# A change to a kernel

A Trainium2 kernel in raw Bass. Each change is traced through the code before it is run; then its result is given, and at the end why.

## The inputs

From the reference program:

~~~python
D_MODEL = 1024
BATCH = 1
SEQ = 1024
DEPTH = 1
DEC_BATCH = 8
DEC_SEQ = 1
PAST_LEN = 8192
PAGE_SIZE = 128
CONV_DIM = D_MODEL // 2
CONV_GROUPS = 8
CONV_WIDTH = 3
N_HEADS = 8
V_HEAD_DIM = (D_MODEL - CONV_DIM) // N_HEADS
QK_NOPE_DIM = 64
QK_ROPE_DIM = 32
Q_RANK = 384
KV_RANK = 256
MIX_DIM = CONV_DIM + N_HEADS * V_HEAD_DIM
IN_DIM = 3 * CONV_DIM + Q_RANK + KV_RANK + QK_ROPE_DIM
D_FF = -(-8 * D_MODEL // 768) * 256
ROPE_THETA = 10000.0
Q_BLOCK = 128
LN_EPS = 1e-5
RMS_EPS = 1e-6
ALPHA = (2 * DEPTH) ** 0.25
BETA = (8 * DEPTH) ** -0.25
SM_SCALE = (QK_NOPE_DIM + QK_ROPE_DIM) ** -0.5
NEG_INF = -1e30
kernel_name = 'hymba_conv_mla_deepnorm_adaln_step'
_drawn_inputs = setup_inputs
def setup_inputs(seed: int = 0) -> dict:
    key = jax.random.key(seed)
    ks = jax.random.split(key, 26)
    f32 = jnp.float32
    n_pages = PAST_LEN // PAGE_SIZE
    n_phys = (5 * DEC_BATCH * n_pages) // 4
    def nrm(k, shape, s):
        return jax.random.normal(k, shape, f32) * s
    page_table = jax.random.permutation(ks[5], n_phys)[:DEC_BATCH * n_pages].reshape(DEC_BATCH, n_pages).astype(jnp.int32)
    return {
        'x_prompt': nrm(ks[0], (BATCH, SEQ, D_MODEL), 1.0),
        'x_sample': nrm(ks[1], (DEC_BATCH, DEC_SEQ, D_MODEL), 1.0),
        'cache_latent': nrm(ks[2], (DEPTH, n_phys, PAGE_SIZE, KV_RANK), 1.0),
        'cache_k_rope': nrm(ks[3], (DEPTH, n_phys, PAGE_SIZE, QK_ROPE_DIM), 1.0),
        'state_conv': nrm(ks[4], (DEPTH, DEC_BATCH, CONV_WIDTH - 1, CONV_DIM), 1.0),
        'page_table': page_table,
        'c_prompt': nrm(ks[6], (BATCH, D_MODEL), 1.0),
        'c_sample': nrm(ks[7], (DEC_BATCH, D_MODEL), 1.0),
        'w_ada': nrm(ks[8], (DEPTH, D_MODEL, 6 * D_MODEL), 0.1 * D_MODEL ** -0.5),
        'b_ada': nrm(ks[9], (DEPTH, 6 * D_MODEL), 0.01),
        'w_in': nrm(ks[10], (DEPTH, D_MODEL, IN_DIM), D_MODEL ** -0.5),
        'conv_w': nrm(ks[11], (DEPTH, CONV_WIDTH, CONV_DIM), CONV_WIDTH ** -0.5),
        'g_q': 1.0 + nrm(ks[12], (DEPTH, Q_RANK), 0.02),
        'g_kv': 1.0 + nrm(ks[13], (DEPTH, KV_RANK), 0.02),
        'w_uq': nrm(ks[14], (DEPTH, Q_RANK, N_HEADS, QK_NOPE_DIM + QK_ROPE_DIM), Q_RANK ** -0.5),
        'w_uk': nrm(ks[15], (DEPTH, KV_RANK, N_HEADS, QK_NOPE_DIM), KV_RANK ** -0.5),
        'w_uv': nrm(ks[16], (DEPTH, KV_RANK, N_HEADS, V_HEAD_DIM), KV_RANK ** -0.5),
        'w_o': nrm(ks[17], (DEPTH, MIX_DIM, D_MODEL), BETA * MIX_DIM ** -0.5),
        'ln1_g': 1.0 + nrm(ks[18], (DEPTH, D_MODEL), 0.02),
        'ln1_b': nrm(ks[19], (DEPTH, D_MODEL), 0.01),
        'w_gate': nrm(ks[20], (DEPTH, D_MODEL, D_FF), D_MODEL ** -0.5),
        'w_up': nrm(ks[21], (DEPTH, D_MODEL, D_FF), D_MODEL ** -0.5),
        'w_down': nrm(ks[22], (DEPTH, D_FF, D_MODEL), BETA * D_FF ** -0.5),
        'ln2_g': 1.0 + nrm(ks[23], (DEPTH, D_MODEL), 0.02),
        'ln2_b': nrm(ks[24], (DEPTH, D_MODEL), 0.01),
    }
def setup_inputs(seed=0):
    import zlib
    import numpy as np
    out = dict(_drawn_inputs(seed))
    spreads = {}
    factors = {'cache_latent': 8.0,
     'cache_k_rope': 8.0,
     'g_q': 8.0,
     'g_kv': 2.703,
     'ln1_g': 2.79,
     'ln1_b': 5.432,
     'ln2_g': 2.904,
     'ln2_b': 5.696}
    for name, (base, spread) in spreads.items():
        noise = np.random.default_rng([zlib.crc32(name.encode()), seed]).standard_normal(out[name].shape)
        drawn = base * np.exp(spread * noise) if base else spread * noise
        out[name] = __import__('jax').numpy.asarray(drawn.astype(out[name].dtype))
    for name, factor in factors.items():
        out[name] = (out[name] * factor).astype(out[name].dtype)
    return out
~~~

## The kernel

This version passes the check below. Parts that the changes do not touch are left out, as marked.

~~~python
from contextlib import ExitStack
import concourse.bass as bass
from concourse import mybir
F32 = mybir.dt.float32
F32R = mybir.dt.float32r
I32 = mybir.dt.int32
U32 = mybir.dt.uint32
ALU = mybir.AluOpType
ACT = mybir.ActivationFunctionType
AX_X = mybir.AxisListType.X
P = 128
D = 1024
KD = D // P
SEQ = 1024
NS = 8
TT = SEQ + NS
CONV = 512
KC = CONV // P
H = 8
NOPE, ROPE, HD, VD = 64, 32, 96, 64
# ... lines 21 to 28 left out
SM = float(HD) ** -0.5
LN_EPS, RMS_EPS = 1e-5, 1e-6
CH = [(0, 384), (384, 384), (768, TT - 768)]
NEG = -1e30
class Order:
    def __init__(self, eng, sem, base=0):
        self.eng, self.sem, self.base, self.n = eng, sem, base, 0
# ... lines 36 to 50 left out
        self.ps = ctx.enter_context(nc.psum_tensor("ps", [P, 8, 512], F32))
        self.ident = self.sb("ident", [P, P])
        self.modT = self.sb("modT", [P, 6 * KD, NS + 1])
        self.attn_sT = self.sb("attn_sT", [P, KC, NS])
    def sb(self, name, shape, dt=F32):
        return self.ctx.enter_context(self.nc.sbuf_tensor(name, shape, dt))
    def sem(self, name):
        self.stage_sems.append(self.nc.alloc_semaphore(name=name))
        return self.stage_sems[-1]
# ... lines 60 to 68 left out
        def sb(name, shape, dt=F32):
            return scope.enter_context(nc.sbuf_tensor(name, shape, dt))
        sem = core.sem
        ps, ident, modT = core.ps, core.ident, core.modT
# ... lines 73 to 115 left out
        V = {n: i + 1 for i, n in enumerate(["bxT", "cT", "wukT", "uT", "mean", "cqn", "lat", "kr",
                                             "cqT", "latT", "q", "qT"])}
# ... lines 118 to 187 left out
                def turn(n):
                    pe.wait_ge(row_out, n + 1)
                    wait(pe, mod_out, n)
                    for m in range(4):
                        last = pe.transpose(ps[:, 0, m * 9:m * 9 + 9], mod_row[:, n % 2, m * P:(m + 1) * P], ident[0:9, 0:9])
                    last.then_inc(ada_turned, 1)
# ... lines 194 to 247 left out
                    order.mark(dve.tensor_scalar(S["row"][part, :], S["row"][part, :], -32 * j, None, ALU.add))
# ... lines 249 to 344 left out
def phase_decode(core, io, S):
    nc = core.nc
    with ExitStack() as scope:
        def sb(name, shape, dt=F32):
            return scope.enter_context(nc.sbuf_tensor(name, shape, dt))
        sem = core.sem
        ps, ident = core.ps, core.ident
# ... lines 352 to 362 left out
        mx = sb("mx", [64, 1])
        mrow = sb("mrow", [1, 64])
        mh = sb("mh", [1, H])
        negm = sb("negm", [64, 1])
# ... lines 367 to 369 left out
        PT, PK, PSC, PO, PM = (0, 2), 4, 5, 6, 7
        lat_in = [sem(f"lat_in{j}") for j in range(RAW)]
        kr_in = [sem(f"kr_in{j}") for j in range(RAW)]
        idx_set, kr_split, transposed, scored = sem("idx_set"), sem("kr_split"), sem("transposed"), sem("scored")
        nat_hi, nat_lo, lt_hi, lt_lo, krT_out = sem("nat_hi"), sem("nat_lo"), sem("lt_hi"), sem("lt_lo"), sem("krT_out")
        z_set, s_copied, s_added, mx_out = sem("z_set"), sem("s_copied"), sem("s_added"), sem("mx_out")
        m_turned, m_row, m_spread, negm_out = sem("m_turned"), sem("m_row"), sem("m_spread"), sem("negm_out")
        exp_out, p_turned, pT_hi, pT_lo = sem("exp_out"), sem("p_turned"), sem("pT_hi"), sem("pT_lo")
        weighed, o_out = sem("weighed"), sem("o_out")
# ... lines 379 to 442 left out
                def weigh(i, t):
                    m, c = i * 16 + t, t % NCH
                    g = (i * 16 + t - t % 8) // 8 if isinstance(i, int) else i * 2 + t // 8
                    if t % 8 == 0:
                        pe.wait_ge(pT_lo, g + 1)
                        wait(pe, o_out, g)
                    pe.wait_ge(nat_lo, m + 1)
                    for tok in range(4):
                        for hl in range(2):
                            last = pe.matmul(ps[0:16, PO, 0:KVR + 2],
                                             pT[:, (t // 8) % 2, tok, t % 8].rearrange("p a h -> p (a h)"),
                                             nat[:, hl, c, tok, :], start=t % 8 == 0 and tok == 0 and hl == 0,
                                             stop=t % 8 == 7 and tok == 3 and hl == 1)
                    last.then_inc(weighed, 1)
# ... lines 457 to 617 left out
class DecodeJoin:
    def __init__(self, core, scope, S):
        def sb(name, shape, dt=F32):
            return scope.enter_context(core.nc.sbuf_tensor(name, shape, dt))
# ... lines 622 to 628 left out
        self.rows_in, self.top_out, self.e_out, self.normed, self.turned, self.oT_out, self.valued, self.done = (
            core.lasting_sem("join_" + n) for n in ("rows_in", "top", "e", "normed", "turned", "oT", "valued", "done"))
# ... lines 631 to 636 left out
        self.den = sb("den", [NS * H, 1])
# ... lines 638 to 646 left out
    def weigh(self, dve):
        order = Order(dve, self.order)
        m_all, m_top, e_all, fin = self.m_all, self.m_top, self.e_all, self.fin
        dve.wait_ge(self.rows_in, 16 * self.fetches)
        order.mark(dve.tensor_copy(m_all[:, 0:2], self.rows[:, :, 0, KVR + 2]))
        order.then(dve.tensor_copy(m_all[:, 2:3], self.s_rows[:]))
        order.then(dve.reduce_max(m_top[:], m_all[:], AX_X))
        order.mark(dve.tensor_tensor(self.half[:], self.rows[:, :, 0, 0:KVR + 1], self.rows[:, :, 1, 0:KVR + 1], ALU.add))
        dve.tensor_scalar(m_top[:], m_top[:], -1.0, None, ALU.mult).then_inc(self.top_out, 1)
        dve.wait_ge(self.e_out, 1)
        order.mark(dve.tensor_scalar(fin[:, 0:KVR], self.lat_rows[:], e_all[:, 2:3], None, ALU.mult))
        order.then(dve.tensor_copy(fin[:, KVR:KVR + 1], e_all[:, 2:3]))
        order.then(dve.scalar_tensor_tensor(fin[:], self.half[:, 0], e_all[:, 0:1], fin[:], ALU.mult, ALU.add))
        order.then(dve.scalar_tensor_tensor(fin[:], self.half[:, 1], e_all[:, 1:2], fin[:], ALU.mult, ALU.add))
        order.then(dve.reciprocal(self.den[:], fin[:, KVR:KVR + 1]))
        dve.tensor_scalar(fin[:, 0:KVR], fin[:, 0:KVR], self.den[:], None, ALU.mult).then_inc(self.normed, 1)
    def exp(self, act):
        act.wait_ge(self.top_out, 1)
        act.activation(self.e_all[:], self.m_all[:], ACT.Exp, bias=self.m_top[:]).then_inc(self.e_out, 1)
    def turn(self, pe, bank):
        pe.wait_ge(self.normed, 1)
        for k in range(KV):
            last = pe.transpose(self.core.ps[:, bank, k * 64:(k + 1) * 64], self.fin[:, k * P:(k + 1) * P],
                                self.core.ident[0:64, 0:64])
        last.then_inc(self.turned, 1)
# ... lines 672 to 686 left out
def split_passes(left, right, k=None):
    return ((left[0], right[0]), (left[0], right[1]), (left[1], right[0]))
def phase_modulate_x(core, io, M):
    nc = core.nc
    ps, ident, modT, U = core.ps, core.ident, core.modT, M["U"]
    sem = core.sem
    with ExitStack() as scope:
        def sb(name, shape, dt=F32):
            return scope.enter_context(nc.sbuf_tensor(name, shape, dt))
# ... lines 696 to 701 left out
        turned, u_hi, u_32, u_lo, wn_hi, wn_lo = (sem(n) for n in ("xa_turned", "u_hi", "u_32", "u_lo", "wn_hi", "wn_lo"))
# ... lines 703 to 705 left out
        units = [(g, k) for g in range(4) for k in range(KD)]
        with nc.Block() as block:
# ... lines 708 to 733 left out
            def _(act):
                for n, (g, k) in enumerate(units):
                    act.wait_ge(turned, n + 1)
                    act.activation(U[:, 0, k, g * 256:(g + 1) * 256], ps[:, n % 4, 0:256], ACT.Identity,
                                   bias=modT[:, k, NS:NS + 1], scale=modT[:, KD + k, NS:NS + 1]).then_inc(u_hi, 1)
# ... lines 739 to 743 left out
            def _(dve):
# ... lines 745 to 751 left out
                for n, (g, k) in enumerate(units):
# ... lines 753 to 756 left out
                    at = U[:, :, k, g * 256:(g + 1) * 256]
# ... lines 758 to 763 left out
def phase_low_rank(core, io, M):
    nc = core.nc
    ps, ident, U = core.ps, core.ident, M["U"]
    sem = core.sem
    NT = SEQ // P
    with ExitStack() as scope:
        def sb(name, shape, dt=F32):
            return scope.enter_context(nc.sbuf_tensor(name, shape, dt))
# ... lines 772 to 784 left out
        turned, t_hi, t_lo, shifted, order_s, st_turned = (sem(n) for n in (
# ... lines 786 to 793 left out
        with nc.Block() as block:
# ... lines 795 to 811 left out
            def _(pe):
# ... lines 813 to 817 left out
                def turn(t):
                    pe.wait_ge(normed, t + 1)
                    wait(pe, t_lo, t - 1)
                    if t == 1:
                        pe.wait_ge(join.done, 2)
                    if t == 0:
                        pe.wait_ge(order_s, 2)
                    b = 4 + 2 * (t % 2)
                    for k in range(KQ):
                        pe.transpose(ps[:, b, k * P:(k + 1) * P], cn[:, t % 2, k * P:(k + 1) * P], ident[:])
                    for k in range(KV):
                        pe.transpose(ps[:, b + 1, k * P:(k + 1) * P], cn[:, t % 2, QR + k * P:QR + (k + 1) * P], ident[:])
                    pe.transpose(ps[0:ROPE, b + 1, 256:384], cn[:, t % 2, QR + KVR:], ident[:]).then_inc(turned, 1)
# ... lines 831 to 850 left out
            def _(act):
                def hi(t):
                    act.wait_ge(turned, t + 1)
                    b = 4 + 2 * (t % 2)
                    tok = slice(t * P, (t + 1) * P)
                    act.activation(cqT[:, 0, :, tok], ps[:, b, 0:QR].rearrange("p (k n) -> p k n", n=P), ACT.Copy)
                    act.activation(latT[:, 0, :, tok], ps[:, b + 1, 0:KVR].rearrange("p (k n) -> p k n", n=P), ACT.Copy).then_inc(t_hi, 1)
                join.exp(act)
                for t in range(NT):
# ... lines 860 to 862 left out
                    act.activation(sq[:], ps[:, b, 0:QR], ACT.Square, accum_out=stat[:, t % 2, 0:1]).then_inc(sq1, 1)
                    act.wait_ge(sq1, t + 1)
                    act.activation(sq[:, 0:KVR], ps[:, b + 1, 0:KVR], ACT.Square, accum_out=stat[:, t % 2, 1:2]).then_inc(squared, 1)
# ... lines 866 to 871 left out
            def _(dve):
# ... lines 873 to 876 left out
                def lo(t):
                    dve.wait_ge(t_hi, t + 1)
                    b = 4 + 2 * (t % 2)
                    tok = slice(t * P, (t + 1) * P)
                    order.mark(dve.tensor_copy(krT[ROPE * 2:ROPE * 3, 0, tok], ps[0:ROPE, b + 1, 256:384]))
                    order.mark(dve.tensor_tensor(cqT[:, 1, :, tok], ps[:, b, 0:QR].rearrange("p (k n) -> p k n", n=P),
                                                 cqT[:, 0, :, tok].bitcast(F32), ALU.subtract))
                    order.then(dve.tensor_tensor(latT[:, 1, :, tok], ps[:, b + 1, 0:KVR].rearrange("p (k n) -> p k n", n=P),
                                                 latT[:, 0, :, tok].bitcast(F32), ALU.subtract))
                    dve.tensor_tensor(krT[ROPE * 2:ROPE * 3, 1, tok], ps[0:ROPE, b + 1, 256:384],
                                      krT[ROPE * 2:ROPE * 3, 0, tok].bitcast(F32), ALU.subtract).then_inc(t_lo, 1)
                dve.wait_ge(small_in, 80)
                join.weigh(dve)
                for t in range(NT):
# ... lines 891 to 894 left out
                    dve.tensor_scalar(st[:, 3:4], st[:, 1:2], 1.0 / KVR, RMS_EPS, ALU.mult, ALU.add).then_inc(mean, 1)
                    order.mark(dve.tensor_copy(kin[:], ps[:, b + 1, KVR:KVR + ROPE]))
                    if t >= 2:
                        dve.wait_ge(turned, t - 1)
# ... lines 899 to 919 left out
                dve.wait_ge(t_lo, NT)
def phase_conv(core, io, M):
    nc = core.nc
    ps, U, Mc = core.ps, M["U"], M["Mc"]
    sem = core.sem
    HALF = KD // 2
    with ExitStack() as scope:
        def sb(name, shape, dt=F32):
            return scope.enter_context(nc.sbuf_tensor(name, shape, dt))
# ... lines 929 to 932 left out
        o32 = sb("conv_o", [P, 2, 384])
# ... lines 934 to 946 left out
        with nc.Block() as block:
# ... lines 948 to 967 left out
            def split_hi(act, j):
# ... lines 969 to 971 left out
                act.activation(whl[:, n % 2, 0, f * HALF:(f + 1) * HALF], raw[:, f], ACT.Copy).then_inc(w_hi, 1)
            def split_lo(dve, j):
                n, f = halves[j]
                dve.wait_ge(w_hi, j + 1)
                at = whl[:, n % 2, :, f * HALF:(f + 1) * HALF]
                dve.tensor_tensor(at[:, 1], raw[:, f], at[:, 0].bitcast(F32), ALU.subtract).then_inc(w_lo, 1)
            @block.scalar
            def _(act):
                split_hi(act, 0)
                split_hi(act, 1)
                for n in range(3 * KC):
# ... lines 983 to 985 left out
                    if n % 3 == 0:
                        for c, (t0, tn) in enumerate(CH):
# ... lines 988 to 990 left out
                            act.activation(hy[:, t0:t0 + tn], ps[:, u % 6, 0:tn], ACT.Copy).then_inc(read, 1)
                    if n % 3 == 2:
                        for c, (t0, tn) in enumerate(CH):
                            v = 3 * (n // 3) + c
                            act.wait_ge(gated, v + 1)
                            act.activation(Mc[:, 0, n // 3, t0:t0 + tn], o32[:, v % 2, 0:tn], ACT.Copy).then_inc(o_hi, 1)
            @block.vector
            def _(dve):
# ... lines 999 to 1002 left out
                for n in range(3 * KC):
# ... lines 1004 to 1021 left out
                    if n % 3 == 2:
                        for c, (t0, tn) in enumerate(CH):
# ... lines 1024 to 1030 left out
                            dve.tensor_tensor(Mc[:, 1, k, t0:t0 + tn], o32[:, v % 2, 0:tn],
                                              Mc[:, 0, k, t0:t0 + tn].bitcast(F32), ALU.subtract).then_inc(o_lo, 1)
                dve.wait_ge(o_lo, 3 * KC)
def phase_prompt_attention(core, io, M):
    nc = core.nc
    ps, ident = core.ps, core.ident
    sem = core.sem
    cqT, latT, krT, Ma = M["cqT"], M["latT"], M["krT"], M["Ma"]
    NT = SEQ // P
# ... lines 1040 to 1073 stand in the diff
                body(i)
        def later(i):
            return not isinstance(i, int)
        with nc.Block() as block:
            @block.sync
            def _(sp):
                sp.dma_start(trig[NOPE:P, :], io["rope_T"]).then_inc(trig_in, 16)
                def body(i):
# ... lines 1082 to 1086 left out
                    for hh in range(2):
                        for n, (dst, src) in enumerate(((slice(0, HD), slice(0, HD)), (slice(HD, HD + 16), slice(NOPE + 16, HD)),
                                         (slice(HD + 16, P), slice(NOPE, NOPE + 16)))):
                            s_ap = uq_d[:, :, bass.ds(i * 2 + hh, 1), src].rearrange("p k h d -> p k (h d)")
                            if hh == 0 and n == 0 and later(i):
                                sp.wait_ge(trig_in, 16)
                                sp.wait_ge(w_lo, done)
                            sp.dma_start(uq[:, :, hh, dst], s_ap).then_inc(w_in_s, 16)
                    sp.dma_start(uk[:], uk_d[:, :, bass.ds(i * P, P)]).then_inc(w_in_s, 16)
                    sp.dma_start(uv[:], uv_d[:, :, bass.ds(i * P, P)]).then_inc(w_in_s, 16)
                pairs(body, sp)
            @block.gpsimd
# ... lines 1099 to 1106 stand in the diff
                    act.wait_ge(w_in_s, i * 128 + 128)
                    if later(i):
                        act.wait_ge(proj, i * 8)
                    act.activation(uq2[:, 0], uq[:], ACT.Copy)
# ... lines 1111 to 1117 stand in the diff
                        act.activation(QT[0:NOPE, 0, hh, c * 512:(c + 1) * 512], ps[0:NOPE, n, :], ACT.Copy).then_inc(q_hi, 1)
                    for n in range(2):
                        act.wait_ge(proj, i * 8 + 5 + n)
                        for hh in range(2):
                            last = act.activation(KT[0:NOPE, 0, hh, n * 512:(n + 1) * 512],
                                                  ps[NOPE * hh:NOPE * hh + NOPE, 4 + n, :], ACT.Copy)
# ... lines 1124 to 1165 stand in the diff
                        hh, c = n // 2, n % 2
                        j = 0
                        for k in range(KQ):
                            for w, x in split_passes([uq2[:, hl, k, hh] for hl in range(2)],
                                                     [cqT[:, hl, k, c * 512:(c + 1) * 512] for hl in range(2)]):
                                last = pe.matmul(ps[:, n, :], w, x, start=j == 0, stop=j == 3 * KQ - 1)
                                j += 1
# ... lines 1173 to 1181 left out
                    for b in range(2):
                        for tt in range(4):
                            t = 4 * b + tt
                            j = 0
                            for k in range(KV):
                                for x, w in split_passes([latT[:, hl, k, t * P:(t + 1) * P] for hl in range(2)],
                                                         [ukv2[:, hl, 1, k] for hl in range(2)]):
# ... lines 1189 to 1233 stand in the diff
                order0 = Order(dve, sample_set)
# ... lines 1235 to 1242 stand in the diff
                    order.mark(dve.tensor_tensor(uq2[:, 1], uq[:], uq2[:, 0].bitcast(F32), ALU.subtract))
                    for n, x in enumerate((uk, uv)):
                        last = dve.tensor_tensor(ukv2[:, 1, n], x[:], ukv2[:, 0, n].bitcast(F32), ALU.subtract)
                    last.then_inc(w_lo, 1)
                    for n in range(4):
                        hh, c = n // 2, n % 2
                        tok = slice(c * 512, (c + 1) * 512)
                        dve.wait_ge(q_hi, i * 4 + n + 1)
                        order.mark(dve.tensor_tensor(QT[0:NOPE, 1, hh, tok], ps[0:NOPE, n, :], QT[0:NOPE, 0, hh, tok].bitcast(F32), ALU.subtract))
                        order.mark(dve.tensor_tensor(r1[NOPE:HD], ps[NOPE:HD, n, :], trig[NOPE:HD, tok], ALU.mult))
                        order.then(dve.tensor_tensor(r2[NOPE:HD], ps[HD:P, n, :], trig[HD:P, tok], ALU.mult))
                        order.then(dve.tensor_tensor(r1[NOPE:HD], r1[NOPE:HD], r2[NOPE:HD], ALU.add))
                        order.then(dve.tensor_copy(QT[NOPE:HD, 0, hh, tok], r1[NOPE:HD]))
                        order.then(dve.tensor_tensor(QT[NOPE:HD, 1, hh, tok], r1[NOPE:HD], QT[NOPE:HD, 0, hh, tok].bitcast(F32), ALU.subtract))
                    for n in range(2):
                        dve.wait_ge(k_hi, i * 2 + n + 1)
                        tok = slice(n * 512, (n + 1) * 512)
                        for hh in range(2):
                            order.mark(dve.tensor_tensor(KT[0:NOPE, 1, hh, tok], ps[NOPE * hh:NOPE * hh + NOPE, 4 + n, :],
# ... lines 1262 to 1314 stand in the diff
                order0.then(dve.tensor_copy(Ma[:, 0, :, SEQ:], core.attn_sT[:]))
                order0.then(dve.tensor_tensor(Ma[:, 1, :, SEQ:], core.attn_sT[:], Ma[:, 0, :, SEQ:].bitcast(F32), ALU.subtract))
TILES = [(t, P) for t in range(SEQ // P)] + [(SEQ // P, NS)]
CHT = [[0, 1, 2], [3, 4, 5], [6, 7, 8]]
class Norm:
    def __init__(self, core, sb, name, x_rows, g, b, banks):
# ... lines 1321 to 1329 left out
        self.gb_in, self.x_in, self.turned, self.rest = s("gb_in"), [s("x_in0"), s("x_in1")], s("turned"), s("rest")
        self.summed, self.var, self.root_out, self.normed = s("summed"), s("var"), s("root"), s("normed")
        self.scaled, self.done, self.order = s("scaled"), s("done"), s("order")
# ... lines 1333 to 1340 left out
    def turn(self, pe, t, zT):
        rows = TILES[t][1]
        wait(pe, self.summed, t - 1)
        for m in range(KD):
            last = pe.transpose(self.core.ps[0:rows, self.banks[t % 2] + m // 4, (m % 4) * P:(m % 4 + 1) * P],
                                zT(m), self.core.ident[:])
        last.then_inc(self.turned, 1)
    def stats(self, dve, t, freed=None):
# ... lines 1349 to 1351 left out
        dve.wait_ge(self.turned, t + 1)
# ... lines 1353 to 1355 left out
        dve.scalar_tensor_tensor(y, self.x[0:rows, s], ALPHA,
                                 self.core.ps[0:rows, b:b + 2, :].rearrange("p b n -> p (b n)"),
                                 ALU.mult, ALU.add).then_inc(self.summed, 1)
# ... lines 1359 to 1365 left out
        dve.tensor_scalar(mv[:, 2:3], mv[:, 1:2], LN_EPS, None, ALU.add).then_inc(self.var, 1)
# ... lines 1367 to 1370 left out
    def scale(self, dve, t):
        rows, s = TILES[t][1], t % 2
        y, mv = self.y[0:rows, s], self.mv[0:rows, s]
        dve.wait_ge(self.root_out, t + 1)
        dve.reciprocal(mv[:, 3:4], mv[:, 3:4]).then_inc(self.recip, 1)
        dve.wait_ge(self.recip, t + 1)
        dve.tensor_scalar(y, y, mv[:, 0:1], mv[:, 3:4], ALU.subtract, ALU.mult).then_inc(self.normed, 1)
    def affine(self, pool, t):
# ... lines 1379 to 1383 left out
        pool.tensor_tensor(y, y, self.g[0:rows], ALU.mult).then_inc(self.scaled, 1)
        pool.wait_ge(self.scaled, t + 1)
        pool.tensor_tensor(y, y, self.b[0:rows], ALU.add).then_inc(self.done, 1)
def phase_output_projection(core, io, M):
    nc = core.nc
    ps, ident, modT = core.ps, core.ident, core.modT
    sem = core.sem
    X = M["X"]
    with ExitStack() as scope:
        def sb(name, shape, dt=F32):
            return scope.enter_context(nc.sbuf_tensor(name, shape, dt))
# ... lines 1395 to 1404 left out
        w_hi, w_lo, summed, gated, y_used = (sem("wo_" + n) for n in ("hi", "lo", "summed", "gated", "y_used"))
        back, u_hi, u_32, u_lo = (sem("u2_" + n) for n in ("back", "hi", "32", "lo"))
# ... lines 1407 to 1417 left out
        with nc.Block() as block:
# ... lines 1419 to 1481 left out
            def _(act):
                def step(c, what, t):
# ... lines 1484 to 1486 left out
                    elif rows == P:
                        for h in range(2):
                            act.wait_ge(back, 2 * t + h + 1)
                            act.wait_ge(summed, 8 * (c + 1))
                            for j in range(4):
                                k = 4 * h + j
                                act.activation(X(0, k)[:, t * P:(t + 1) * P], ps[:, 7, j * P:(j + 1) * P], ACT.Identity,
                                               bias=modT[:, 3 * KD + k, NS:NS + 1],
                                               scale=modT[:, 4 * KD + k, NS:NS + 1]).then_inc(u_hi, 1)
# ... lines 1496 to 1498 left out
                for c in range(3):
                    for m in range(KD):
                        n = 8 * c + m
                        if c < 2:
                            act.wait_ge(summed, n + 1)
                            act.activation(yT[:, c % 2, m, :], ps[:, n % 3, 0:384], ACT.Copy,
                                           scale=modT[:, 2 * KD + m, NS:NS + 1]).then_inc(gated, 1)
# ... lines 1506 to 1568 left out
def phase_ffn(core, io, M):
    nc = core.nc
    ps, ident, modT = core.ps, core.ident, core.modT
    sem = core.sem
    X = M["X"]
    NF = FF // P
    with ExitStack() as outer:
        acc = outer.enter_context(nc.sbuf_tensor("acc", [P, KD, TT], F32))
        with ExitStack() as scope:
            def sb(name, shape, dt=F32):
                return scope.enter_context(nc.sbuf_tensor(name, shape, dt))
# ... lines 1580 to 1599 left out
            with nc.Block() as block:
# ... lines 1601 to 1680 left out
                def _(dve):
# ... lines 1682 to 1685 left out
                    def body(i, first, last):
# ... lines 1687 to 1703 left out
                        for c, (t0, tn) in enumerate(CH):
                            for m in range(KD):
                                q = 8 * c + m
                                dve.wait_ge(down, i * 24 + q + 1)
                                at = acc[:, m, t0:t0 + tn]
# ... lines 1709 to 1775 left out
            def sb(name, shape, dt=F32):
                return decode_scope.enter_context(nc.sbuf_tensor(name, shape, dt))
# ... lines 1778 to 1787 left out
def prompt(core, io, new_token):
    nc = core.nc
    io["x1_scratch"] = nc.dram_tensor("x1_scratch", [TT, D], F32, kind="Internal").ap()
    Mc, Ma = core.sb("mix_conv", [P, 2, KC, TT], F32R), core.sb("mix_attn", [P, 2, KC, TT], F32R)
    c_flat, a_flat = (m[:].rearrange("p a k t -> p (a k t)") for m in (Mc, Ma))
    M = dict(Mc=Mc, Ma=Ma, Xh=(Mc, Ma), X=lambda hl, k: (Mc, Ma)[k // KC][:, hl, k % KC, :],
# ... lines 1794 to 1796 left out
    with ExitStack() as scope:
        def sb(name, shape, dt=F32):
            return scope.enter_context(nc.sbuf_tensor(name, shape, dt))
        M["cqT"], M["latT"] = sb("cqT_hl", [P, 2, KQ, SEQ], F32R), sb("latT_hl", [P, 2, KV, SEQ], F32R)
        with ExitStack() as inner:
            M["U"] = inner.enter_context(nc.sbuf_tensor("U", [P, 2, KD, TT], F32R))
            M["stateT"] = inner.enter_context(nc.sbuf_tensor("stateT", [P, KC, NS, 2], F32))
            M["convT"] = inner.enter_context(nc.sbuf_tensor("convT", [P, KC, 3], F32))
# ... lines 1805 to 1819 left out
    inv = (1.0 / (np.float32(10000.0) ** (np.arange(0, ROPE, 2, dtype=np.float32) / np.float32(ROPE)))).astype(np.float32)
# ... lines 1821 to 1848 left out
~~~

## The check

Each version is built for the chip and then run in the instruction-level simulator with its race detector on. The run must end, and the outputs must be finite and agree with the reference within bounds. A version can fail by a data race, a semaphore race, a deadlock, NaN or inf, wrong values, a read of memory that it has not written, or a refusal by the build. The simulator fills memory that was never written with NaN and refuses most reads of bytes that still belong to an earlier tile.

## Change 1, to the kernel above

~~~diff
--- before.py
+++ after.py
@@ -1040,34 +1040,45 @@
     with ExitStack() as scope:
         def sb(name, shape, dt=F32):
             return scope.enter_context(nc.sbuf_tensor(name, shape, dt))
-        QT = sb("QT", [HD, 2, 2, SEQ], F32R)
-        KT = sb("KT", [HD, 2, 2, SEQ], F32R)
-        V = sb("V", [P, 2, NT, 2 * VD], F32R)
-        prob = sb("prob", [P, 2, SEQ])
-        PT = sb("PT", [P, 2, 2, SEQ], F32R)
+        QT = sb("QT", [HD + 1, 2, 2, SEQ], F32R)
+        KT = sb("KT", [HD + 1, 2, 2, SEQ], F32R)
+        V = sb("V", [P, 2, NT, 2, VD + 1], F32R)
+        prob = sb("prob", [P, 2, 512])
+        PT = sb("PT", [P, 4, 2, 512], F32R)
         uq = sb("uq_raw", [P, KQ, 2, P])
         uk = sb("uk_raw", [P, KV, P])
         uv = sb("uv_raw", [P, KV, P])
         uq2 = sb("uq_hl", [P, 2, KQ, 2, P], F32R)
         ukv2 = sb("ukv_hl", [P, 2, 2, KV, P], F32R)
         trig = sb("trig", [P, SEQ])
-        mask = sb("mask", [P, P])
+        mask = sb("mask", [P, 2, P])
+        mask_r = sb("mask_r", [P, 2, P], F32R)
+        ident_r = sb("ident_r", [P, P], F32R)
         r1 = sb("rot1", [HD, 512])
         r2 = sb("rot2", [HD, 512])
-        mx = sb("pmx", [P, 2])
-        negm = sb("pnegm", [P, 2])
-        den = sb("pden", [P, 2])
-        rden = sb("prden", [P, 2])
+        top = sb("top", [P, 2 * NT])
+        o_raw = sb("o_raw", [VD + 1, 2, 512])
+        rden = sb("prden", [1, 2, 512])
+        o32 = sb("o32", [P, 2, 512])
+        ones = sb("ones_pa", [1, VD])
         w_in_s, trig_in, mask_ok = sem("pa_w_in"), sem("pa_trig_in"), sem("pa_mask")
         w_hi, w_lo, proj = sem("pa_w_hi"), sem("pa_w_lo"), sem("pa_proj")
-        q_hi, q_lo, rot, k_hi, k_lo, v_hi, v_lo = (sem("pa_" + n) for n in ("q_hi", "q_lo", "rot", "k_hi", "k_lo", "v_hi", "v_lo"))
-        scored, negm_out, exp_out, inv_out, scaled = (sem("pa_" + n) for n in ("scored", "negm", "exp", "inv", "scaled"))
-        turned, pt_hi, pt_lo, weighed, a_hi, a_lo = (sem("pa_" + n) for n in ("turned", "pt_hi", "pt_lo", "weighed", "a_hi", "a_lo"))
-        order_s, kr_set, sample_set = sem("pa_order"), sem("pa_kr"), sem("pa_sample")
-        proj_read, masked, max_out = sem("pa_proj_read"), sem("pa_masked"), sem("pa_max")
+        q_hi, k_hi, v_hi = (sem("pa_" + n) for n in ("q_hi", "k_hi", "v_hi"))
+        top_ps, top_out, row_ps, row_set = (sem("pa_" + n) for n in ("top_ps", "top_out", "row_ps", "row_set"))
+        scored, exp_out, pt_hi, pt_lo, weighed = (sem("pa_" + n) for n in ("scored", "exp", "pt_hi", "pt_lo", "weighed"))
+        o_out, inv_out, inv_ps, o_scaled, a_hi, a_lo = (sem("pa_" + n) for n in ("o_out", "inv", "inv_ps", "o_scaled", "a_hi", "a_lo"))
+        order_s, sample_set, const_set = sem("pa_order"), sem("pa_sample"), sem("pa_const")
+        proj_read = sem("pa_proj_read")
         flat = ps[:, :, :].rearrange("p b n -> p (b n)")
         units = [(hh, qb) for hh in range(2) for qb in range(NT)]
-        NU = len(units)
+        groups = [(hh, c) for hh in range(2) for c in range(2)]
+        blocks = [(G, kb, max(0, kb - 4 * c) * P) for G, (hh, c) in enumerate(groups) for kb in range(4 * c + 4)]
+        NU, NB, NGR = len(units), len(blocks), len(groups)
+        LAST = [n for n in range(NB) if n + 1 == NB or blocks[n + 1][0] != blocks[n][0]]
+        UNITS_AT = {0: (4, 5), 1: (6, 7), 4: (8,), 5: (9,), 6: (10,), 7: (11,), 8: (12,), 9: (13,), 10: (14,), 11: (15,)}
+        ROW_AT = {3: 1, 10: 2, 14: 3}
+        OUT_AT = {n + 4: G for G, n in enumerate(LAST)}
+        STEPS = NB + 9
         def pairs(body, eng):
             body(0)
             with eng.Fori(1, H // 2) as i:
@@ -1099,8 +1110,10 @@
             def _(pool):
                 pool.memset(mask[:], 0.0).then_inc(mask_ok, 1)
                 pool.wait_ge(mask_ok, 1)
-                pool.affine_select(out=mask[:], in_=mask[:], compare_op=ALU.is_ge, fill=NEG, base=0,
+                pool.affine_select(out=mask[:, 0], in_=mask[:, 0], compare_op=ALU.is_ge, fill=NEG, base=0,
                                    pattern=[[-1, P]], channel_multiplier=1).then_inc(mask_ok, 1)
+                pool.affine_select(out=mask[:, 1], in_=mask[:, 1], compare_op=ALU.is_ge, fill=NEG, base=0,
+                                   pattern=[[1, P]], channel_multiplier=-1).then_inc(mask_ok, 1)
             @block.scalar
             def _(act):
                 def body(i):
@@ -1111,7 +1124,7 @@
                     act.activation(ukv2[:, 0, 0], uk[:], ACT.Copy)
                     act.activation(ukv2[:, 0, 1], uv[:], ACT.Copy).then_inc(w_hi, 1)
                     if later(i):
-                        act.wait_ge(weighed, i * NU)
+                        act.wait_ge(weighed, i * NB)
                     for n in range(4):
                         hh, c = n // 2, n % 2
                         act.wait_ge(proj, i * 8 + n + 1)
@@ -1124,42 +1137,55 @@
                         last.then_inc(k_hi, 1)
                     for n in range(2):
                         act.wait_ge(proj, i * 8 + 7 + n)
-                        act.activation(V[:, 0, 4 * n:4 * n + 4, :].rearrange("p t d -> p (t d)"), ps[:, 6 + n, :], ACT.Copy)\
+                        act.activation(V[:, 0, 4 * n:4 * n + 4, :, 0:VD], ps[:, 6 + n, :].rearrange("p (t h d) -> p t h d", t=4, h=2), ACT.Copy)\
                            .then_inc(v_hi, 1)
-                    def exp(u):
-                        hh, qb = units[u]
-                        act.wait_ge(negm_out, i * NU + u + 1)
-                        if u >= 2 or later(i):
-                            act.wait_ge(turned, i * NU + u - 1)
-                        n = (qb + 1) * P
-                        act.activation(prob[:, u % 2, 0:n], flat[:, 1024 * (u % 2):1024 * (u % 2) + n], ACT.Exp,
-                                       bias=negm[:, u % 2:u % 2 + 1], scale=SM, accum_out=den[:, u % 2:u % 2 + 1]).then_inc(exp_out, 1)
-                    def hi(u):
-                        hh, qb = units[u]
-                        act.wait_ge(turned, i * NU + u + 1)
-                        if u >= 2 or later(i):
-                            act.wait_ge(weighed, i * NU + u - 1)
-                        n = (qb + 1) * P
-                        act.activation(PT[:, u % 2, 0, 0:n], flat[:, 2048:2048 + n], ACT.Copy).then_inc(pt_hi, 1)
-                    def out_hi(b):
-                        hh, q0 = b // 2, (b % 2) * 512
-                        act.wait_ge(weighed, i * NU + 4 * b + 4)
-                        act.activation(Ma[VD * hh:VD * hh + VD, 0, bass.ds(i, 1), q0:q0 + 512].rearrange("p a n -> p (a n)"),
-                                       ps[0:VD, 6 + b % 2, :], ACT.Copy).then_inc(a_hi, 1)
-                    exp(0)
-                    exp(1)
-                    for u in range(NU):
-                        hi(u)
-                        if u + 2 < NU:
-                            exp(u + 2)
-                        if u % 4 == 0 and u:
-                            out_hi(u // 4 - 1)
-                    out_hi(3)
+                    def exp(n):
+                        q0 = blocks[n][2]
+                        act.wait_ge(scored, i * NB + n + 1)
+                        if n >= 2 or later(i):
+                            act.wait_ge(pt_lo, i * NB + n - 1)
+                        act.activation(prob[:, n % 2, q0:], ps[:, 4 + n % 2, q0:], ACT.Exp, scale=SM).then_inc(exp_out, 1)
+                    def hi(n):
+                        q0 = blocks[n][2]
+                        act.wait_ge(exp_out, i * NB + n + 1)
+                        if n >= 4 or later(i):
+                            act.wait_ge(weighed, i * NB + n - 3)
+                        act.activation(PT[:, n % 4, 0, q0:], prob[:, n % 2, q0:], ACT.Copy).then_inc(pt_hi, 1)
+                    def row(G):
+                        hh, c = groups[G]
+                        act.wait_ge(row_ps, i * NGR + G + 1)
+                        act.activation(QT[HD:HD + 1, 0, hh, c * 512:(c + 1) * 512], ps[0:1, 7, :], ACT.Copy, scale=-1.0)\
+                           .then_inc(row_set, 1)
+                    def out(G):
+                        act.wait_ge(weighed, i * NB + LAST[G] + 1)
+                        if G >= 2 or later(i):
+                            act.wait_ge(o_scaled, i * NGR + G - 1)
+                        act.activation(o_raw[:, G % 2], ps[0:VD + 1, 6, :], ACT.Copy).then_inc(o_out, 1)
+                    def out_hi(G):
+                        hh, c = groups[G]
+                        act.wait_ge(o_scaled, i * NGR + G + 1)
+                        act.activation(Ma[VD * hh:VD * hh + VD, 0, bass.ds(i, 1), c * 512:(c + 1) * 512].rearrange("p a n -> p (a n)"),
+                                       o32[VD * hh:VD * hh + VD, G % 2], ACT.Copy).then_inc(a_hi, 1)
+                    row(0)
+                    for n in range(STEPS):
+                        if n < NB:
+                            exp(n)
+                        if 1 <= n <= NB:
+                            hi(n - 1)
+                        if n - 1 in ROW_AT:
+                            row(ROW_AT[n - 1])
+                        if n in OUT_AT:
+                            out(OUT_AT[n])
+                        if n - 4 in OUT_AT:
+                            out_hi(OUT_AT[n - 4])
+                    assert STEPS > LAST[-1] + 8
                 pairs(body, act)
             @block.tensor
             def _(pe):
                 def body(i):
                     pe.wait_ge(w_lo, i + 1)
+                    if not later(i):
+                        pe.wait_ge(const_set, 8)
                     if later(i):
                         pe.wait_ge(a_lo, i * 4)
                     for n in range(4):
@@ -1189,45 +1215,73 @@
                                     last = pe.matmul(ps[:, 6 + b, tt * P:(tt + 1) * P], x, w, start=j == 0, stop=j == 3 * KV - 1)
                                     j += 1
                         last.then_inc(proj, 1)
-                    def score(u):
+                    def unit(u):
                         hh, qb = units[u]
-                        if u >= 2:
-                            pe.wait_ge(exp_out, i * NU + u - 1)
+                        if u >= 2 or later(i):
+                            pe.wait_ge(top_out, i * NU + u - 1)
                         for c in range((qb + 4) // 4):
                             n = min(512, (qb + 1) * P - c * 512)
-                            for j, (q, k) in enumerate(split_passes([QT[:, hl, hh, qb * P:(qb + 1) * P] for hl in range(2)],
-                                                                    [KT[:, hl, hh, c * 512:c * 512 + n] for hl in range(2)])):
-                                last = pe.matmul(ps[:, 2 * (u % 2) + c, 0:n], q, k, start=j == 0, stop=j == 2)
+                            diagonal = c == qb // 4
+                            last = pe.matmul(ps[:, 2 * (u % 2) + c, 0:n], QT[0:HD, 0, hh, qb * P:(qb + 1) * P],
+                                             KT[0:HD, 0, hh, c * 512:c * 512 + n], start=True, stop=not diagonal)
+                            if diagonal:
+                                last = pe.matmul(ps[:, 2 * (u % 2) + c, n - P:n], ident_r[:], mask_r[:, 0], start=False, stop=True)
+                        last.then_inc(top_ps, 1)
+                    def row(G):
+                        pe.wait_ge(top_out, i * NU + 4 * G + 4)
+                        if G in (1, 3):
+                            pe.wait_ge(row_set, i * NGR + G)
+                        if G == 2:
+                            pe.wait_ge(o_scaled, i * NGR + 1)
+                        for j in range(4):
+                            last = pe.matmul(ps[0:1, 7, j * P:(j + 1) * P], top[:, 4 * G + j:4 * G + j + 1], ident[:],
+                                             start=True, stop=True)
+                        last.then_inc(row_ps, 1)
+                    def score(n):
+                        G, kb, q0 = blocks[n]
+                        hh, c = groups[G]
+                        pe.wait_ge(row_set, i * NGR + G + 1)
+                        if n >= 2 or later(i):
+                            pe.wait_ge(exp_out, i * NB + n - 1)
+                        diagonal = kb >= 4 * c
+                        for j, (k, q) in enumerate(split_passes([KT[:, hl, hh, kb * P:(kb + 1) * P] for hl in range(2)],
+                                                                [QT[:, hl, hh, c * 512 + q0:(c + 1) * 512] for hl in range(2)])):
+                            last = pe.matmul(ps[:, 4 + n % 2, q0:], k, q, start=j == 0, stop=j == 2 and not diagonal)
+                        if diagonal:
+                            last = pe.matmul(ps[:, 4 + n % 2, q0:q0 + P], ident_r[:], mask_r[:, 1], start=False, stop=True)
                         last.then_inc(scored, 1)
-                    def turn(u):
-                        hh, qb = units[u]
-                        pe.wait_ge(scaled, i * NU + u + 1)
-                        if u:
-                            pe.wait_ge(pt_lo, i * NU + u)
-                        for kb in range(qb + 1):
-                            last = pe.transpose(flat[:, 2048 + kb * P:2048 + (kb + 1) * P], prob[:, u % 2, kb * P:(kb + 1) * P], ident[:])
-                        last.then_inc(turned, 1)
-                    def weigh(u):
-                        hh, qb = units[u]
-                        pe.wait_ge(pt_lo, i * NU + u + 1)
-                        if u >= 8 and u % 4 == 0:
-                            pe.wait_ge(a_lo, i * 4 + u // 4 - 1)
-                        j = 0
-                        for kb in range(qb + 1):
-                            for v, p in split_passes([V[:, hl, kb, hh * VD:(hh + 1) * VD] for hl in range(2)],
-                                                     [PT[:, u % 2, hl, kb * P:(kb + 1) * P] for hl in range(2)]):
-                                last = pe.matmul(ps[0:VD, 6 + (u // 4) % 2, (u % 4) * P:(u % 4 + 1) * P], v, p,
-                                                 start=j == 0, stop=j == 3 * (qb + 1) - 1)
-                                j += 1
+                    def weigh(n):
+                        G, kb, q0 = blocks[n]
+                        hh, c = groups[G]
+                        pe.wait_ge(pt_lo, i * NB + n + 1)
+                        if kb == 0 and (G or later(i)):
+                            pe.wait_ge(o_out, i * NGR + G)
+                        for j, (v, p) in enumerate(split_passes([V[:, hl, kb, hh, :] for hl in range(2)],
+                                                                [PT[:, n % 4, hl, q0:] for hl in range(2)])):
+                            last = pe.matmul(ps[0:VD + 1, 6, q0:], v, p, start=kb == 0 and j == 0, stop=n in LAST and j == 2)
                         last.then_inc(weighed, 1)
+                    def spread(G):
+                        pe.wait_ge(inv_out, i * NGR + G + 1)
+                        if G < 2:
+                            pe.wait_ge(row_set, i * NGR + (2, 4)[G])
+                        else:
+                            pe.wait_ge(o_scaled, i * NGR + G)
+                        pe.matmul(ps[0:VD, 7, :], ones[:], rden[:, G % 2], start=True, stop=True).then_inc(inv_ps, 1)
                     pe.wait_ge(proj_read, i * 2 + 2)
-                    score(0)
-                    score(1)
-                    for u in range(NU):
-                        turn(u)
-                        if u + 2 < NU:
-                            score(u + 2)
-                        weigh(u)
+                    for u in range(4):
+                        unit(u)
+                    row(0)
+                    for n in range(STEPS):
+                        if n < NB:
+                            score(n)
+                        for u in UNITS_AT.get(n, ()):
+                            unit(u)
+                        if n in ROW_AT:
+                            row(ROW_AT[n])
+                        if n - 2 in OUT_AT:
+                            spread(OUT_AT[n - 2])
+                        if 3 <= n < NB + 3:
+                            weigh(n - 3)
                 pairs(body, pe)
             @block.vector
             def _(dve):
@@ -1235,8 +1289,15 @@
                 for hh in range(2):
                     order0.mark(dve.tensor_copy(KT[NOPE:HD, :, hh, :], krT[NOPE:HD].bitcast(F32)))
                 order0.wait()
+                for hl in range(2):
+                    dve.memset(KT[HD:HD + 1, hl].bitcast(F32), 1.0 - hl).then_inc(const_set, 1)
+                    dve.memset(V[:, hl, :, :, VD:].bitcast(F32), 1.0 - hl).then_inc(const_set, 1)
+                dve.memset(QT[HD:HD + 1, 1].bitcast(F32), 0.0).then_inc(const_set, 1)
+                dve.memset(ones[:], 1.0).then_inc(const_set, 1)
+                dve.tensor_copy(ident_r[:], ident[:]).then_inc(const_set, 1)
+                dve.wait_ge(mask_ok, 3)
+                dve.tensor_copy(mask_r[:], mask[:]).then_inc(const_set, 1)
                 dve.wait_ge(trig_in, 16)
-                dve.wait_ge(mask_ok, 2)
                 def body(i):
                     order = Order(dve, order_s, i * 29)
                     dve.wait_ge(w_hi, i + 1)
@@ -1262,53 +1323,47 @@
                                                          KT[0:NOPE, 0, hh, tok].bitcast(F32), ALU.subtract))
                     for n in range(2):
                         dve.wait_ge(v_hi, i * 2 + n + 1)
-                        dve.tensor_tensor(V[:, 1, 4 * n:4 * n + 4, :].rearrange("p t d -> p (t d)"), ps[:, 6 + n, :],
-                                          V[:, 0, 4 * n:4 * n + 4, :].rearrange("p t d -> p (t d)").bitcast(F32),
+                        dve.tensor_tensor(V[:, 1, 4 * n:4 * n + 4, :, 0:VD], ps[:, 6 + n, :].rearrange("p (t h d) -> p t h d", t=4, h=2),
+                                          V[:, 0, 4 * n:4 * n + 4, :, 0:VD].bitcast(F32),
                                           ALU.subtract).then_inc(proj_read, 1)
-                    def top(u):
+                    def unit(u):
                         hh, qb = units[u]
-                        n = (qb + 1) * P
-                        base = 1024 * (u % 2)
-                        dve.wait_ge(scored, i * NU + u + 1)
-                        if u >= 2 or later(i):
-                            dve.wait_ge(exp_out, i * NU + u - 1)
-                        diag = flat[:, base + qb * P:base + n]
-                        dve.tensor_tensor(diag, diag, mask[:], ALU.add).then_inc(masked, 1)
-                        dve.wait_ge(masked, i * NU + u + 1)
-                        dve.reduce_max(mx[:, u % 2:u % 2 + 1], flat[:, base:base + n], AX_X).then_inc(max_out, 1)
-                        dve.wait_ge(max_out, i * NU + u + 1)
-                        dve.tensor_scalar(negm[:, u % 2:u % 2 + 1], mx[:, u % 2:u % 2 + 1], -SM, None, ALU.mult).then_inc(negm_out, 1)
-                    def inverse(u):
-                        hh, qb = units[u]
-                        n = (qb + 1) * P
-                        dve.wait_ge(exp_out, i * NU + u + 1)
-                        dve.reciprocal(rden[:, u % 2:u % 2 + 1], den[:, u % 2:u % 2 + 1]).then_inc(inv_out, 1)
-                        dve.wait_ge(inv_out, i * NU + u + 1)
-                        dve.tensor_scalar(prob[:, u % 2, 0:n], prob[:, u % 2, 0:n], rden[:, u % 2:u % 2 + 1], None, ALU.mult).then_inc(scaled, 1)
-                    def lo(u):
-                        hh, qb = units[u]
-                        n = (qb + 1) * P
-                        dve.wait_ge(pt_hi, i * NU + u + 1)
-                        dve.tensor_tensor(PT[:, u % 2, 1, 0:n], flat[:, 2048:2048 + n], PT[:, u % 2, 0, 0:n].bitcast(F32),
+                        dve.wait_ge(top_ps, i * NU + u + 1)
+                        dve.reduce_max(top[:, u:u + 1], flat[:, 1024 * (u % 2):1024 * (u % 2) + (qb + 1) * P], AX_X).then_inc(top_out, 1)
+                    def lo(n):
+                        q0 = blocks[n][2]
+                        dve.wait_ge(pt_hi, i * NB + n + 1)
+                        dve.tensor_tensor(PT[:, n % 4, 1, q0:], prob[:, n % 2, q0:], PT[:, n % 4, 0, q0:].bitcast(F32),
                                           ALU.subtract).then_inc(pt_lo, 1)
-                    def out_lo(b):
-                        hh, q0 = b // 2, (b % 2) * 512
-                        dve.wait_ge(a_hi, i * 4 + b + 1)
-                        at = Ma[VD * hh:VD * hh + VD, :, bass.ds(i, 1), q0:q0 + 512]
-                        dve.tensor_tensor(at[:, 1].rearrange("p a n -> p (a n)"), ps[0:VD, 6 + b % 2, :],
+                    def inverse(G):
+                        dve.wait_ge(o_out, i * NGR + G + 1)
+                        dve.reciprocal(rden[:, G % 2], o_raw[VD:VD + 1, G % 2]).then_inc(inv_out, 1)
+                    def scale(G):
+                        hh = groups[G][0]
+                        dve.wait_ge(inv_ps, i * NGR + G + 1)
+                        if G >= 2 or later(i):
+                            dve.wait_ge(a_lo, i * NGR + G - 1)
+                        dve.tensor_tensor(o32[VD * hh:VD * hh + VD, G % 2], ps[0:VD, 7, :], o_raw[0:VD, G % 2], ALU.mult)\
+                           .then_inc(o_scaled, 1)
+                    def out_lo(G):
+                        hh, c = groups[G]
+                        dve.wait_ge(a_hi, i * NGR + G + 1)
+                        at = Ma[VD * hh:VD * hh + VD, :, bass.ds(i, 1), c * 512:(c + 1) * 512]
+                        dve.tensor_tensor(at[:, 1].rearrange("p a n -> p (a n)"), o32[VD * hh:VD * hh + VD, G % 2],
                                           at[:, 0].rearrange("p a n -> p (a n)").bitcast(F32), ALU.subtract).then_inc(a_lo, 1)
-                    top(0)
-                    top(1)
-                    inverse(0)
-                    for u in range(NU):
-                        lo(u)
-                        if u + 1 < NU:
-                            inverse(u + 1)
-                        if u + 2 < NU:
-                            top(u + 2)
-                        if u % 4 == 0 and u:
-                            out_lo(u // 4 - 1)
-                    out_lo(3)
+                    for u in range(4):
+                        unit(u)
+                    for n in range(STEPS):
+                        for u in UNITS_AT.get(n, ()):
+                            unit(u)
+                        if 1 <= n <= NB:
+                            lo(n - 1)
+                        if n - 1 in OUT_AT:
+                            inverse(OUT_AT[n - 1])
+                        if n - 3 in OUT_AT:
+                            scale(OUT_AT[n - 3])
+                        if n - 4 in OUT_AT:
+                            out_lo(OUT_AT[n - 4])
                     assert order.n == 29
                 pairs(body, dve)
                 dve.wait_ge(a_lo, 16)
~~~

### Trace

1. The diff, hunk by hunk.
 - Allocation: QT and KT grow to 97 partitions. V gains a 65th column per head. prob becomes `[P, 2, 512]` and PT `[P, 4, 2, 512]`. mask doubles and rden becomes `[1, 2, 512]`; mask_r, ident_r, top, o_raw, o32 and ones are new. Many semaphores are replaced. groups, blocks, LAST, UNITS_AT, ROW_AT, OUT_AT and STEPS are new.
 - gpsimd: two affine_selects, so mask_ok reaches 3.
 - scalar: the wait on weighed uses NB, V is written strided, and exp, hi, row, out and out_hi run in a loop over STEPS.
 - tensor: a const_set wait; unit in banks 0-3, row and spread in bank 7, score in banks 4-5, weigh in bank 6.
 - vector: constants, the V low half, then unit, lo, inverse, scale and out_lo.

2. The tables with numbers. groups = (0,0), (0,1), (1,0), (1,1). The blocks per group are `4 * c + 4`, that is 4, 8, 4, 8, so NB = 24, NGR = 4 and NU = 16. Group 0 holds n = 0..3, group 1 n = 4..11, group 2 n = 12..15 and group 3 n = 16..23. LAST = [3, 11, 15, 23], OUT_AT = {7:0, 15:1, 19:2, 27:3} and STEPS = 33. The last out_hi falls at n = 31, so the assert (33 > 31) holds.

3. Constants: who writes row 96 of KT and QT and column 64 of V before PE reads them? The DVE loop over hl gives four increments, and QT's low row, ones, ident_r and mask_r give four more: eight in all. PE's first body has `pe.wait_ge(const_set, 8)`. DVE reaches these before `body(0)` and waits on `mask_ok` 3, which gpsimd's three instructions supply. All eight increments come from one engine and the wait asks for the total. The high row of QT comes from `row(G)` on the scalar engine. That dependence is followed in step 7.

4. Is the new arithmetic right? In split_passes, row 96 contributes 1·(-max), 1·0 and 0·(-max), hence -max once. The -max rounding is common to all keys of a query, so it cancels in the normalisation. Mask half 0 keeps q >= k with queries on partitions; half 1 keeps `q - k >= 0` with keys on partitions, matching the transposed block. A diagonal block starts at query `c * 512 + q0` = kb*P, so the triangle sits on columns q0 to q0+P. The mask matmul has start=False on columns that the same group has just written, so the written-bits are set and it adds. The Trainium skill's PSUM page states that per-element rule. For weigh, kb = 0 always has q0 = 0, so the first start covers all 512 columns. Column 64 sums p_hi + p_lo, the denominator. No wrong value appears here.

5. Operand legality. Row 96 starts a quadrant. `rden` reads o_raw partition 64 and writes partition 0. `scale` has one PSUM input (bank 7) and one SBUF input, which meets the limit of one PSUM tensor input for VectorE. No output exceeds 512 fp32, so each fits its bank. The memsets write F32 views of F32R tensors; the Trainium skill does not say whether the builder objects, so no verdict rests on it.

6. The prelude of the first trip (i = 0). PE waits `proj_read` 2 and issues units 0 to 3. Units 2 and 3 wait top_out 1 and 2, and DVE's four units supply those. Then PE `row(0)` waits top_out 4, writes bank 7 and raises row_ps to 1. The scalar engine's `row(0)` stands before its loop, waits row_ps 1 and raises row_set to 1. PE at n = 0: `score(0)` waits row_set 1, met; then units 4 and 5 follow. The scalar engine's `exp(0)` waits scored 1, met. This part moves.

7. Question: does row_set reach 2 before group 1 needs it? PE at n = 3 runs `score(3)` (group 0, row_set 1), then `if n in ROW_AT: row(ROW_AT[n])`, which is `row(1)`. It waits top_out 8, which DVE gives in its steps 0 and 1, and row_set 1. It raises row_ps to 2. PE then does `weigh(0)`, which waits pt_lo 1; DVE's `lo(0)` in its step 1 supplies it after the scalar engine's `hi(0)`. PE proceeds to n = 4.
 - PE at n = 4: `score(4)`. blocks[4] belongs to G = 1, so `pe.wait_ge(row_set, i * NGR + G + 1)` asks for row_set >= 2.
 - row_set is raised only by the scalar engine's `row`. `row(1)` is called under `if n - 1 in ROW_AT: row(ROW_AT[n - 1])`, that is with n - 1 = 3, in the scalar engine's step n = 4.
 - Within step 4 that call comes third. First is `if n < NB: exp(n)`, that is `exp(4)`, whose first line is `act.wait_ge(scored, i * NB + n + 1)`, scored >= 5.
 - scored rises once per `score(n)`. After scores 0 to 3 it is 4, and the fifth increment is attached to `score(4)`'s last matmul.

8. Can anything break that cycle? `exp(4)` stands ahead of `row(1)` in the scalar engine's stream, and that queue is strict FIFO, so a blocked wait holds `row(1)` back. `score(4)` on PE stands behind its own wait on row_set 2. A LDWEIGHTS pull-ahead would not raise scored: the increment is on the matmul. No other printed line increments row_set or scored; both names are new or re-created for this phase. With i = 0, row_set = 1 against 2 and scored = 4 against 5 stay as they are. The scalar engine waits for PE and PE waits for the scalar engine.

9. The other rows, for comparison. `row(2)` is issued by PE at n = 10 and by the scalar engine at n = 11, ahead of `exp(12)`, where group 2 begins. `row(3)` is issued at 14 and 15, ahead of `exp(16)`. Those two have one step of slack. `row(1)` at key 3 has none, because group 1 begins at n = 4, the very step in which the scalar engine would run it.

10. Remaining places, briefly. Slot reuse of prob: exp waits pt_lo n-1 and `lo` waits pt_hi before that, so both readers of a half finish first. PT with four slots: hi waits weighed n-3. Bank 6: `weigh` at kb = 0 waits o_out. Bank 7 use by row and spread is interleaved through row_set and o_scaled: spread(0) waits row_set 2, and row(2) waits o_scaled 1. Nothing here fails before step 7, since step 4 of the first pair is reached before any second use of bank 6.

11. Weighing. The cycle of step 7 holds on every schedule, in the first head pair, with fixed numbers. The memset views of step 5 could at most bring a build objection that no printed line shows. The forecast is that the run stops with the scalar engine at `exp(4)` and the tensor engine at `score(4)`, a deadlock.

Verdict before the run: it deadlocks (chance of passing: 2 in 100).

### Result

The version deadlocked.

~~~text
DeadlockException: Deadlock detected!
simulate(): machine quiescent with 17 timeline(s) still parked — deadlock:
  core 0 I-11951: parked on SemWait { wait: SyncWait { sync_type: semaphore, id: 116, ant_name: Some("pa_w_lo"), wait_mode: sem_ge_reg, wait_value: None, wait_reg: Some("SP_SP_pairs_fori_5770_i_snap_5773") }, receive_overhead_ns: 0 }
  core 0 I-5872: parked on SemWait { wait: SyncWait { sync_type: semaphore, id: 125, ant_name: Some("pa_scored"), wait_mode: sem_ge_imm, wait_value: Some(5), wait_reg: None }, receive_overhead_ns: 4 }
  core 0 I-6499: parked on SemWait { wait: SyncWait { sync_type: semaphore, id: 124, ant_name: Some("pa_row_set"), wait_mode: sem_ge_imm, wait_value: Some(2), wait_reg: None }, receive_overhead_ns: 12 }
  core 0 I-7388: parked on SemWait { wait: SyncWait { sync_type: semaphore, id: 121, ant_name: Some("pa_top_ps"), wait_mode: sem_ge_imm, wait_value: Some(9), wait_reg: None }, receive_overhead_ns: 7 }
[cut]
~~~

## Trying a fix

Step 7 found this fault. The parked waits `pa_scored` 5 and `pa_row_set` 2 are the first lines of `exp(4)` and the group 1 `score(4)`. `pa_top_ps` 9 is the vector engine at `unit(8)`, held up behind `score(4)`. The message is cut. Key 3 of `ROW_AT` must come one step earlier.

~~~diff
--- before.py
+++ after.py
@@ -1077,5 +1077,5 @@
         LAST = [n for n in range(NB) if n + 1 == NB or blocks[n + 1][0] != blocks[n][0]]
         UNITS_AT = {0: (4, 5), 1: (6, 7), 4: (8,), 5: (9,), 6: (10,), 7: (11,), 8: (12,), 9: (13,), 10: (14,), 11: (15,)}
-        ROW_AT = {3: 1, 10: 2, 14: 3}
+        ROW_AT = {2: 1, 10: 2, 14: 3}
         OUT_AT = {n + 4: G for G, n in enumerate(LAST)}
         STEPS = NB + 9
~~~

At n = 2 the tensor engine issues `row(1)`; its `top_out` 8 comes from vector steps 0 and 1. The scalar engine then raises `row_set` to 2 in step 3, after `exp(3)`, which needs only `scored` 4. Bank 7 stays guarded by `row_set` 1. Rows 2 and 3, the spreads and the bank 6 handovers recount without a cycle. The remaining risk is a race or a numerical fault that the early stop hid. Chance of passing: 85 in 100.

The patched version passed the check.

The run confirms that moving key 3 to 2 ends the deadlock and that the check finds no second fault behind it; the patched version was not run on a chip. The patch cures the fault. It gives up having `score(3)` ahead of `row(1)`. Calling `row` before `exp` in the scalar step is another place by the same reading of the code; it was not run. The forecast's `exp(3)` "needs only `scored` 4" is false: it also waits for `pt_lo` 2.

## Why change 1 failed

The deciding rule comes from the code, with the statement of the Trainium skill's PSUM page that ScalarE's queue is strict FIFO: a call that raises a semaphore cannot overtake a blocked wait ahead of it. Before the change, `score(u)` waited on `exp_out` of the unit two before, already ahead in the scalar stream, and needed no per-group row. A chip would hang on the same waits; not run.

The trace in hindsight. The forecast was right, by the right cause. Step 7 decided it, and step 8 closes the way out through queue order.

Step 10 is false in one clause, "before any second use of bank 6". The V projection writes `ps[:, 6 + b, ...]` first, and `weigh(0)` writes bank 6 again at PE's n = 3, before step 4. `pe.wait_ge(proj_read, i * 2 + 2)` orders the two.

The doubt in step 5 over the F32 memset views is settled: the build accepted them. The patched version keeps the constants and arithmetic of steps 3 and 4 and every table of step 2, so its pass supports those too.

To carry over. When a loop is software-pipelined over several in-order engines, compare, for each value made once per group, the producer's position in its own stream with the first wait of the next group. A producer queued behind a wait deadlocks when that wait can be met only by work that itself waits for the producer's value.
